# GLA score evacuation and the attention softmax normalisation (engine split and shared row-sum tiles)

A Trainium2 kernel in Tile, reviewed for correctness before it was run.

## The reference

~~~python
import math
import jax, jax.numpy as jnp
from jax import lax
import numpy as np
D_MODEL = 1024
BATCH = 1
SEQ = 512
DEPTH = 1
HEAD_DIM = 64
A_HEADS = 6
A_BRANCHES = ((128, 1), (512, 4), (2048, 16))
B_HEADS = 4
B_KEY_DIM = 32
B_VAL_DIM = 64
B_GATE_RANK = 16
B_GATE_TAU = 16.0
B_CHUNK = 16
C_HEADS = 6
C_BLOCK = 256
C_TOPK = 3
C_QCHUNK = 16
REL_BUCKETS = 32
REL_MAX_DIST = 2048
D_FF = 4 * D_MODEL
EPS = 1e-6
NEG_INF = -1e30
A_WIDTH = A_HEADS * HEAD_DIM
B_QK = B_HEADS * B_KEY_DIM
B_WIDTH = B_HEADS * B_VAL_DIM
C_WIDTH = C_HEADS * HEAD_DIM
MIX_WIDTH = A_WIDTH + B_WIDTH + C_WIDTH
IN_SIZES = (A_WIDTH, A_WIDTH, A_WIDTH, B_QK, B_QK, B_WIDTH, B_WIDTH, B_GATE_RANK, C_WIDTH, C_WIDTH, C_WIDTH)
IN_WIDTH = sum(IN_SIZES)
kernel_name = "hybrid_dilated_gla_moba_block"
def rmsnorm(x, w):
    xf = x.astype(jnp.float32)
    y = xf * lax.rsqrt(jnp.mean(xf * xf, axis=-1, keepdims=True) + EPS)
    return (y * w.astype(jnp.float32)).astype(x.dtype)
def rel_bucket(dist):
    n = jnp.maximum(dist, 0)
    exact = REL_BUCKETS // 2
    logv = jnp.log(jnp.maximum(n, 1).astype(jnp.float32) / exact) / math.log(REL_MAX_DIST / exact)
    large = jnp.minimum(exact + (logv * (REL_BUCKETS - exact)).astype(jnp.int32), REL_BUCKETS - 1)
    return jnp.where(n < exact, n, large)
def dilated_branch(q, k, v, bias_a, window, dilation):
    Bsz, S, H, Dh = q.shape
    L = S // dilation
    span = window // dilation
    blk = min(span, L)
    nb = -(-L // blk)
    Lp = nb * blk
    def sub(t):
        t = t.reshape(Bsz, L, dilation, H, Dh).transpose(0, 2, 1, 3, 4)
        t = jnp.pad(t, ((0, 0), (0, 0), (0, Lp - L), (0, 0), (0, 0)))
        return t.reshape(Bsz, dilation, nb, blk, H, Dh)
    def with_prev(t):
        prev = jnp.pad(t, ((0, 0), (0, 0), (1, 0), (0, 0), (0, 0), (0, 0)))[:, :, :-1]
        return jnp.concatenate([prev, t], axis=3)
    qb = sub(q)
    kc = with_prev(sub(k))
    vc = with_prev(sub(v))
    logits = jnp.einsum('brnqhe,brnkhe->brnhqk', qb, kc, preferred_element_type=jnp.float32) * (Dh ** -0.5)
    steps = jnp.arange(blk)[:, None] + blk - jnp.arange(2 * blk)[None, :]
    band = (steps >= 0) & (steps <= span)
    key_ok = (jnp.arange(nb)[:, None] * blk + jnp.arange(2 * blk)[None, :] - blk) >= 0
    mask = band[None] & key_ok[:, None, :]
    bias = bias_a[:, rel_bucket(steps * dilation)].astype(jnp.float32)
    logits = jnp.where(mask[None, None, :, None], logits + bias[None, None, None], NEG_INF)
    lse = jax.nn.logsumexp(logits, axis=-1)
    p = jnp.exp(logits - lse[..., None])
    out = jnp.einsum('brnhqk,brnkhe->brnqhe', p.astype(v.dtype), vc)
    out = out.reshape(Bsz, dilation, Lp, H, Dh)[:, :, :L].transpose(0, 2, 1, 3, 4).reshape(Bsz, S, H, Dh)
    lse = lse.transpose(0, 1, 2, 4, 3).reshape(Bsz, dilation, Lp, H)[:, :, :L].transpose(0, 2, 1, 3).reshape(Bsz, S, H)
    return out.astype(jnp.float32), lse
def dilated_attention(q, k, v, bias_a):
    outs, lses = [], []
    for window, dilation in A_BRANCHES:
        o, l = dilated_branch(q, k, v, bias_a, window, dilation)
        outs.append(o)
        lses.append(l)
    wts = jax.nn.softmax(jnp.stack(lses), axis=0)
    out = jnp.einsum('gbsh,gbshe->bshe', wts, jnp.stack(outs))
    return out.astype(q.dtype)
def gla(q, k, v, r, a_lr, w_a2, b_a, norm_w):
    f32 = jnp.float32
    Bsz, S, H, dk = q.shape
    dv = v.shape[-1]
    C = B_CHUNK
    N = S // C
    log_a = jax.nn.log_sigmoid((a_lr @ w_a2 + b_a).astype(f32)) / B_GATE_TAU
    def chunks(t):
        return t.astype(f32).reshape(Bsz, N, C, H, -1).transpose(0, 3, 1, 2, 4)
    qc = chunks(q) * (dk ** -0.5)
    kc = chunks(k)
    vc = chunks(v)
    b = jnp.cumsum(chunks(log_a.reshape(Bsz, S, H, dk)), axis=3)
    causal = jnp.tril(jnp.ones((C, C), dtype=bool))
    diff = b[..., :, None, :] - b[..., None, :, :]
    decay = jnp.exp(jnp.where(causal[:, :, None], diff, NEG_INF))
    attn = jnp.einsum('bhnic,bhnjc,bhnijc->bhnij', qc, kc, decay)
    o_intra = jnp.einsum('bhnij,bhnjv->bhniv', attn, vc)
    b_last = b[..., -1, :]
    u = jnp.einsum('bhnjc,bhnjv->bhncv', kc * jnp.exp(b_last[..., None, :] - b), vc)
    def step(state, inp):
        dec, uu = inp
        return dec[..., None] * state + uu, state
    _, s_prev = lax.scan(step, jnp.zeros((Bsz, H, dk, dv), f32),
                         (jnp.moveaxis(jnp.exp(b_last), 2, 0), jnp.moveaxis(u, 2, 0)))
    s_prev = jnp.moveaxis(s_prev, 0, 2)
    o_inter = jnp.einsum('bhnic,bhncv->bhniv', qc * jnp.exp(b), s_prev)
    o = (o_intra + o_inter).transpose(0, 2, 3, 1, 4).reshape(Bsz, S, H, dv)
    o = o * lax.rsqrt(jnp.mean(o * o, axis=-1, keepdims=True) + EPS)
    o = o.reshape(Bsz, S, H * dv) * norm_w.astype(f32) * jax.nn.silu(r.astype(f32))
    return o.astype(q.dtype)
def moba_attention(q, k, v, bias_c):
    f32 = jnp.float32
    Bsz, S, H, Dh = q.shape
    nblk = -(-S // C_BLOCK)
    Sp = nblk * C_BLOCK
    def pad(t):
        return jnp.pad(t, ((0, 0), (0, Sp - S), (0, 0), (0, 0))).transpose(0, 2, 1, 3)
    qp, kp, vp = pad(q), pad(k), pad(v)
    kb = kp.reshape(Bsz, H, nblk, C_BLOCK, Dh)
    vb = vp.reshape(Bsz, H, nblk, C_BLOCK, Dh)
    k_mean = jnp.mean(kb.astype(f32), axis=3)
    qblk = jnp.arange(Sp) // C_BLOCK
    past = jnp.arange(nblk)[None, :] < qblk[:, None]
    gate = jnp.where(past, jnp.einsum('bhsd,bhnd->bhsn', qp.astype(f32), k_mean), NEG_INF)
    topk = min(C_TOPK, nblk)
    _, idx = lax.top_k(gate, topk)
    valid = idx < qblk[None, None, :, None]
    n_q = Sp // C_QCHUNK
    qch = qp.reshape(Bsz, H, n_q, C_QCHUNK, Dh).transpose(2, 0, 1, 3, 4)
    idxch = idx.reshape(Bsz, H, n_q, C_QCHUNK, topk).transpose(2, 0, 1, 3, 4)
    valch = valid.reshape(Bsz, H, n_q, C_QCHUNK, topk).transpose(2, 0, 1, 3, 4)
    b_ix = jnp.arange(Bsz)[:, None, None, None]
    h_ix = jnp.arange(H)[None, :, None, None]
    scale = Dh ** -0.5
    nsel = topk * C_BLOCK
    def one_chunk(args):
        ci, qc_, idx_, val_ = args
        qpos = ci * C_QCHUNK + jnp.arange(C_QCHUNK)
        ksel = kb[b_ix, h_ix, idx_].reshape(Bsz, H, C_QCHUNK, nsel, Dh)
        vsel = vb[b_ix, h_ix, idx_].reshape(Bsz, H, C_QCHUNK, nsel, Dh)
        kpos = (idx_[..., None] * C_BLOCK + jnp.arange(C_BLOCK)).reshape(Bsz, H, C_QCHUNK, nsel)
        l_sel = jnp.einsum('bhqd,bhqkd->bhqk', qc_, ksel, preferred_element_type=f32) * scale
        l_sel = l_sel + bias_c[h_ix, rel_bucket(qpos[None, None, :, None] - kpos)].astype(f32)
        l_sel = jnp.where(jnp.repeat(val_, C_BLOCK, axis=-1), l_sel, NEG_INF)
        own = (ci * C_QCHUNK) // C_BLOCK
        kown = lax.dynamic_slice_in_dim(kp, own * C_BLOCK, C_BLOCK, axis=2)
        vown = lax.dynamic_slice_in_dim(vp, own * C_BLOCK, C_BLOCK, axis=2)
        d_own = qpos[:, None] - (own * C_BLOCK + jnp.arange(C_BLOCK))[None, :]
        l_own = jnp.einsum('bhqd,bhkd->bhqk', qc_, kown, preferred_element_type=f32) * scale
        l_own = jnp.where(d_own[None, None] >= 0, l_own + bias_c[:, rel_bucket(d_own)].astype(f32)[None], NEG_INF)
        p = jax.nn.softmax(jnp.concatenate([l_sel, l_own], axis=-1), axis=-1)
        out = (jnp.einsum('bhqk,bhqkd->bhqd', p[..., :nsel].astype(vsel.dtype), vsel)
               + jnp.einsum('bhqk,bhkd->bhqd', p[..., nsel:].astype(vown.dtype), vown))
        return out
    outs = lax.map(one_chunk, (jnp.arange(n_q), qch, idxch, valch))
    return outs.transpose(1, 0, 3, 2, 4).reshape(Bsz, Sp, H, Dh)[:, :S]
def hybrid_layer(x, norm1_w, w_in, w_a2, b_a, gla_norm_w, w_out, norm2_w, w_ff1, w_ff2, rel_bias):
    Bsz, S, _ = x.shape
    h = rmsnorm(x, norm1_w)
    proj = h @ w_in
    aq, ak, av, bq, bk, bv, br, ba, cq, ck, cv = jnp.split(proj, list(np.cumsum(IN_SIZES)[:-1]), axis=-1)
    def heads(t, n):
        return t.reshape(Bsz, S, n, -1)
    bias_a = rel_bias[:, :A_HEADS].T
    bias_c = rel_bias[:, A_HEADS:].T
    y_a = dilated_attention(heads(aq, A_HEADS), heads(ak, A_HEADS), heads(av, A_HEADS), bias_a)
    y_b = gla(heads(bq, B_HEADS), heads(bk, B_HEADS), heads(bv, B_HEADS), br, ba, w_a2, b_a, gla_norm_w)
    y_c = moba_attention(heads(cq, C_HEADS), heads(ck, C_HEADS), heads(cv, C_HEADS), bias_c)
    mix = jnp.concatenate([y_a.reshape(Bsz, S, A_WIDTH), y_b, y_c.reshape(Bsz, S, C_WIDTH)], axis=-1)
    x = x + mix @ w_out
    h2 = rmsnorm(x, norm2_w)
    x = x + jnp.square(jax.nn.relu(h2 @ w_ff1)) @ w_ff2
    return x
def setup_inputs(seed: int = 0) -> dict:
    key = jax.random.key(seed)
    ks = jax.random.split(key, 14)
    f32 = jnp.float32
    nrm = lambda k, shape, s: (jax.random.normal(k, shape, f32) * s)
    return {
        "x": nrm(ks[0], (BATCH, SEQ, D_MODEL), 1.0),
        "norm1_w": 1.0 + nrm(ks[1], (DEPTH, D_MODEL), 0.02),
        "w_in": nrm(ks[2], (DEPTH, D_MODEL, IN_WIDTH), D_MODEL ** -0.5),
        "gla_w_a2": nrm(ks[3], (DEPTH, B_GATE_RANK, B_QK), B_GATE_RANK ** -0.5),
        "gla_b_a": nrm(ks[4], (DEPTH, B_QK), 0.1),
        "gla_norm_w": 1.0 + nrm(ks[5], (DEPTH, B_WIDTH), 0.02),
        "w_out": nrm(ks[6], (DEPTH, MIX_WIDTH, D_MODEL), MIX_WIDTH ** -0.5),
        "norm2_w": 1.0 + nrm(ks[7], (DEPTH, D_MODEL), 0.02),
        "w_ff1": nrm(ks[8], (DEPTH, D_MODEL, D_FF), D_MODEL ** -0.5),
        "w_ff2": nrm(ks[9], (DEPTH, D_FF, D_MODEL), D_FF ** -0.5),
        "rel_bias": nrm(ks[10], (REL_BUCKETS, A_HEADS + C_HEADS), 0.2),
        "final_norm_w": 1.0 + nrm(ks[11], (D_MODEL,), 0.02),
    }
def reference(x, norm1_w, w_in, gla_w_a2, gla_b_a, gla_norm_w, w_out, norm2_w, w_ff1, w_ff2, rel_bias, final_norm_w):
    for i in range(DEPTH):
        x = hybrid_layer(x, norm1_w[i], w_in[i], gla_w_a2[i], gla_b_a[i], gla_norm_w[i], w_out[i],
                         norm2_w[i], w_ff1[i], w_ff2[i], rel_bias)
    return rmsnorm(x, final_norm_w)
_drawn_inputs = setup_inputs
def setup_inputs(seed=0):
    import zlib
    import numpy as np
    out = dict(_drawn_inputs(seed))
    spreads = {}
    factors = {'norm1_w': 3.58,
     'gla_b_a': 4.015,
     'gla_norm_w': 8.0,
     'norm2_w': 10.307,
     'final_norm_w': 8.026,
     'rel_bias': 3.944}
    for name, (base, spread) in spreads.items():
        noise = np.random.default_rng([zlib.crc32(name.encode()), seed]).standard_normal(out[name].shape)
        drawn = base * np.exp(spread * noise) if base else spread * noise
        out[name] = __import__('jax').numpy.asarray(drawn.astype(out[name].dtype))
    for name, factor in factors.items():
        out[name] = (out[name] * factor).astype(out[name].dtype)
    return out
~~~

## The kernel before

This version passed the check below.

Parts that the change does not touch are left out, as marked.

~~~python
import math
from contextlib import ExitStack
import numpy as np
import concourse.bass as bass
import concourse.tile as tile
from concourse import mybir
from concourse._compat import with_exitstack
F32 = mybir.dt.float32
F32R = mybir.dt.float32r
I32 = mybir.dt.int32
AF = mybir.ActivationFunctionType
OP = mybir.AluOpType
AX = mybir.AxisListType
S = 512
D = 1024
KT = D // 128
NT = S // 128
NB = S // 128
EPS = 1e-6
BIG = 1e30
LEVELS = (64, 32, 16, 8, 4, 2, 1)
KBS = ((2,), (1, 3), (0,))
KO = (3, 4, 0, 1, 2, 5, 6, 7)
TAU = 1.0 / 16.0
LC, LT, LW, LN, WARM = 1.0, 0.5, 1.0, 0.0, 9
SWITCH = 0.2
BIGS, SLOTS, WPAIRS = 25, 52, 5
NC = 4
O_ORDER = (0, 1, 3, 5, 2, 4, 6)
PRODUCTS = ((0, "X", True, ((0, 0),)), (1, "Y", True, ((0, 0),)), (3, "Z", True, ((1, 1),)), (5, "Z", False, ((0, 1),)),
            (2, "X", False, ((0, 1),)), (4, "X", False, ((1, 1),)), (6, "X", False, ((1, 0),)))
class Op:
    def __init__(self, eng, method, args, kw):
        self.eng, self.method, self.args, self.kw = eng, method, args, kw
        self.out = args[0]
        outs = [args[0]]
        inner = [a for a in list(args[1:]) + [v for k, v in kw.items() if k != "accum_out"] if isinstance(a, bass.AP)]
        if kw.get("accum_out") is not None:
            outs.append(kw["accum_out"])
        if method == "tensor_tensor_reduce":
            outs.append(inner.pop())
# ... lines 42 to 60 left out
        elif eng == "scalar":
            few = sum(a.shape[-1] == 1 and n > 4 for a in inner) + ("accum_out" in kw)
            self.cost = 0.09 + n / 1200 + 0.093 * few
        elif eng == "vector":
            many = method in ("tensor_scalar", "tensor_copy") and all(a.space == bass.MemoryType.SB for a in inner)
            rate = 0.52 if many else 6.25 if method == "reciprocal" else 1.04
            if method == "tensor_reduce":
                n = 512
# ... lines 69 to 84 left out
PE, ACT, DVE, POOL, SP = (Engine(n) for n in ("tensor", "scalar", "vector", "gpsimd", "sync"))
class Plan:
    LAT = 0.12
    def __init__(self, nc, resources):
        self.nc = nc
        self.clock = dict(tensor=0.0, scalar=0.0, vector=0.0, gpsimd=0.0, sync=0.0, dge=0.0, dma=0.0)
        self.ready = {}
        self.done = {}
        self.free = {k: [0.0] * n for k, n in resources.items()}
        self.streams = []
# ... lines 95 to 98 left out
    def fire(self, key, t=None):
        self.done[key] = self.now if t is None else t
    def give(self, res):
        self.free[res].append(self.now)
    def start(self, op, at):
        return max([self.clock[op.eng], at] + [self.ready.get(n, 0.0) for n in op.ins])
    def issue(self, op, at):
# ... lines 106 to 108 left out
        if op.mode:
            end += SWITCH * (self.mode not in (None, op.mode))
            self.mode = op.mode
        self.clock[op.eng] = end
# ... lines 113 to 127 left out
    def run(self):
        while self.streams:
            cand, moved = None, False
            for st in list(self.streams):
                while True:
                    if st["item"] is None:
                        try:
                            moved = True
                            self.now = st["sent"] if st["sent"] is not None else st["at"]
                            st["item"] = st["gen"].send(st["sent"])
                        except StopIteration:
# ... lines 139 to 141 left out
                    if isinstance(it, tuple):
# ... lines 143 to 147 left out
                        elif kind == "wait":
                            if key not in self.done:
                                break
                            st["at"] = max(st["at"], self.done[key])
                        else:
                            if not self.free[key]:
                                break
                            t = min(self.free[key])
# ... lines 156 to 177 left out
def hybrid_block_kernel(ctx: ExitStack, tc: tile.TileContext, xT_d, x_d, w0_d, wv_d, wqk_d, wo_d, w1_d, w2_d,
                        nw_d, ba_d, wa2_d, gw_d, fw_d, rb_d, oh_d, cst_d, lm_d, out_d):
    nc = tc.nc
    consts = ctx.enter_context(tc.tile_pool(name="consts", bufs=1))
    wp = ctx.enter_context(tc.tile_pool(name="wp", bufs=BIGS))
    sp = ctx.enter_context(tc.tile_pool(name="sp", bufs=1))
    dr = ctx.enter_context(tc.tile_pool(name="dr", bufs=1, space=bass.MemoryType.DRAM))
    ps = ctx.enter_context(tc.tile_pool(name="ps", bufs=2, space=bass.MemoryType.PSUM))
    ctx.enter_context(tc.manual_schedule())
    BANKS = dict(mm=2, s=2, pt=2, o=1, g=1)
    plan = Plan(nc, dict(BANKS, raw=3, rawv=5, rawo=8, w=WPAIRS, big=BIGS, raw2=3, part=5, lev=4, xp=2))
    spawn, fire, give = plan.spawn, plan.fire, plan.give
    late = dict(copy=LC, tt=LT)
    def slot(name, dt=F32, shape=(128, 512)):
        return sp.tile(list(shape), dt, name=name, tag="slot", bufs=SLOTS)
    def big(name, dt=F32, shape=(128, 1024)):
        return wp.tile(list(shape), dt, name=name, tag="big", bufs=BIGS)
    def small(name, shape):
        return sp.tile(list(shape), F32, name=name, tag="small_" + "_".join(map(str, shape)), bufs=16 if shape[1] <= 2 else 3)
    def bank(tag, name):
        return ps.tile([128, 512], F32, name=name, tag=tag, bufs=BANKS[tag])
# ... lines 199 to 205 left out
    nw = consts.tile([128, 2, KT], F32)
    nw2 = consts.tile([128, KT], F32)
    nnw = consts.tile([128, KT], F32)
    hsel = consts.tile([128, 4], F32)
    bav = consts.tile([128, 1], F32)
    ones = consts.tile([128, 128], F32)
    eps = consts.tile([128, 1], F32)
    rstd = consts.tile([128, NT], F32)
    nrstd = consts.tile([128, NT], F32)
# ... lines 215 to 221 left out
    tab = dr.tile([12, 640], F32, name="tab")
# ... lines 223 to 228 left out
    VB = {}
# ... lines 230 to 322 left out
    def x_sums():
        def block(t, m):
            return t[:, m * 256:(m + 1) * 256]
        def parts_of(n, src, scaled=True):
# ... lines 327 to 333 left out
            else:
                for m in range(4):
                    w_ = nw[:, 0, m:m + 1]
                    yield ACT.activation(block(hi, m), block(src, m), AF.Copy, scale=w_)
                    yield DVE.scalar_tensor_tensor(block(lo, m), block(src, m), w_, f32(block(hi, m)), op0=OP.mult, op1=OP.subtract)
            XS[n] = hi, lo
# ... lines 340 to 343 left out
        for m in range(4):
            yield ACT.activation(block(s, m), xT[4 + m][:, 256:], AF.Copy, scale=nnw[:, 4 + m:5 + m])
        for m in range(4):
            yield DVE.scalar_tensor_tensor(block(s, m), xT[m][:, 256:], nw[:, 0, m:m + 1], block(s, m), op0=OP.mult, op1=OP.add)
# ... lines 348 to 401 left out
    XS = {}
    units = [(i, c) for c in range(NC) for i in (1, 2)]
    quads = {}
    B = {}
# ... lines 406 to 425 left out
    def sums_ff(u, ip):
# ... lines 427 to 430 left out
        def made(n, t):
            B[u, n, ip] = t
            fire(("B", u, n, ip))
        def done(n):
            yield ("wait", ("cut", u, n, ip))
        def loaded_(n):
# ... lines 437 to 441 left out
        if u == units[0]:
# ... lines 443 to 450 left out
            made(4, b12)
            yield from done(3)
            yield from plus(t, (1, 1))
            made(2, t)
        else:
            b12 = None
            if u[0] == 1:
                b12 = yield from loaded_(4)
                b22 = yield from loaded_(5)
                made(5, b22)
                yield from done(0)
                yield from add(t, b12)
            else:
# ... lines 464 to 469 left out
            made(3, t)
            yield from done(3)
            yield from (add(t, b22) if b12 else plus(t, (1, 1)))
            made(2, t)
# ... lines 474 to 477 left out
            else:
                yield from done(5)
                yield from plus(b22, (0, 1))
                made(4, b22)
        yield from done(2)
        yield from plus(t, (1, 0))
        made(6, t)
# ... lines 485 to 513 left out
    def scaled_x(k):
        yield ("wait", ("x", k))
        for c in (slice(0, 256), slice(256, 512)) if k == 0 else (slice(0, 512),):
            yield ACT.activation(xh[k][:, c], xT[k][:, c], AF.Copy, scale=nw[:, 0, k:k + 1])
        fire(("xh", k))
        if k == 0:
# ... lines 520 to 533 left out
    def rsqrt(y, m, t):
        yield ACT.activation(y, m, AF.Ln)
        yield ACT.activation(y, y, AF.Exp, scale=-0.5)
        yield from newton(y, m, t)
    def load_small():
# ... lines 539 to 548 left out
    def row_scale():
# ... lines 550 to 554 left out
        yield [PE.matmul(rsp[:, 2 * t:2 * t + 2], ssx[:, t * 128:(t + 1) * 128], ones[:, :2], start=True, stop=True)
               for t in range(NT)]
        ss = small("ss", (128, NT))
        yield DVE.tensor_scalar(ss[:, :, None], rsp[:, :2 * NT].rearrange("p (t c) -> p t c", c=2)[:, :, :1], 1.0 / D, EPS,
                                op0=OP.mult, op1=OP.add)
        give("mm")
        yield ("wait", "consts")
        tmp = small("tmp4", (128, NT))
        yield from rsqrt(rstd, ss, tmp)
        yield DVE.tensor_scalar(nrstd, rstd, -1.0, None, op0=OP.mult)
# ... lines 565 to 591 left out
    G = {}
    gated = [0, 0]
    mf, mh, ml = [None] * 4, [None] * 4, [None] * 4
    MS = {}
    def mix_out(k, src, res):
# ... lines 597 to 604 left out
        def blocks(n):
            if n in (2, 3):
                MS[n] = []
                for _ in range(2):
                    yield ("take", "big")
                    t = big("ms", F32R)
                    MS[n].append([t[:, j * 256:(j + 1) * 256] for j in range(4)])
            elif n not in MS:
                MS[n] = [[t[:, j] for t in [slot("ms", F32R, (128, 2, 256)) for _ in range(2)] for j in range(2)] for _ in range(2)]
        if i < 4:
# ... lines 615 to 655 left out
    for r in ("s", "s", "o", "g", "pt", "pt"):
        plan.free[r].pop()
    def first():
        for k in range(KT):
            yield ("wait", ("xh", k))
            yield ("wait", ("wh", ("0", k)))
            wh, wl = loaded.pop(("0", k))
            for i, (xx, ww) in enumerate(((xh[k], wh), (xl[k], wh), (xh[k], wl))):
                if i:
                    yield ("wait", (("xl", k), ("w", ("0", k)))[i - 1])
                kw = dict(start=(k == 0 and i == 0), stop=(k == KT - 1 and i == 2))
                yield ([PE.matmul(acc_v[t][:, :272], xx[:, t * 128:(t + 1) * 128], ww[:, :272], **kw) for t in range(NT)]
                       + [PE.matmul(acc_q, ww[:, 272:400], xx, **kw), PE.matmul(acc_k, ww[:, 400:528], xx, **kw)])
            give_w()
            if k == 5:
                fire("first6")
        fire("first")
    def gla():
        yield ("wait", "first")
        yield ("wait", "rstd")
        yield ("wait", "consts")
        alr = small("alr", (128, NT, 16))
        for t in range(NT):
            yield DVE.tensor_scalar(alr[:, t, :], acc_v[t][:, 256:272], rstd[:, t:t + 1], None, op0=OP.mult)
        for t in range(NT):
            yield ACT.activation(vB[t // 2][:, t % 2, :], acc_v[t][:, :256], AF.Copy, scale=rstd[:, t:t + 1])
            give(("s", "s", "o", "g")[t])
        yield ("take", "g")
        alps = bank("g", "alps")
        yield [PE.transpose(alps[:16, t * 128:(t + 1) * 128], alr[:, t, :], ident) for t in range(NT)]
        yield DVE.tensor_copy(alT[:16], alps[:16, :])
        give("g")
        yield ("take", "o")
        zps = bank("o", "zps")
        yield PE.matmul(zps, wa2, alT, start=True, stop=True)
        ab = slot("ab")
        la = slot("la")
        yield ACT.activation(ab, zps, AF.Abs, bias=bav)
        yield DVE.tensor_scalar(la, zps, bav, 0.0, op0=OP.add, op1=OP.min)
        give("o")
        yield ("wait", "R")
        kB = slot("kB")
        yield DVE.tensor_tensor(kB, acc_k, R, op=OP.mult)
        give("pt")
        qB = slot("qB")
        yield DVE.scalar_tensor_tensor(qB, acc_q, 32.0 ** -0.5, R, op0=OP.mult, op1=OP.mult)
        give("pt")
        yield ACT.activation(ab, ab, AF.Exp, scale=-1.0)
        yield ACT.activation(ab, ab, AF.Ln, bias=1.0)
        yield DVE.tensor_tensor(la, la, ab, op=OP.subtract)
        b = slot("b")
        yield DVE.tensor_tensor_scan(b, smask, la, 0.0, op0=OP.mult, op1=OP.add)
        fire("b")
        attn = [slot(f"attn{h}", shape=(128, NB, 128)) for h in range(4)]
        lev = {}
        spawn(levels(b, kB, qB, lev), 1)
        spawn(carry(b, kB, qB), 2)
        for h in range(4):
            yield POOL.memset(attn[h], 0.0)
        for l0 in range(0, len(LEVELS), 2):
            pair = list(enumerate(LEVELS))[l0:l0 + 2]
            for li, _ in pair:
                yield ("wait", ("lev", li))
            lp = []
            for r in ("s", "s", "pt", "pt"):
                yield ("take", r)
                lp.append(bank(r, "lp"))
            ops = []
            for i, (li, L) in enumerate(pair):
                kq = lev.pop(li)
                for n in range(NB):
                    for h in range(4):
                        c = kq[32 * h:32 * h + 32, n * 128:(n + 1) * 128]
                        o = lp[h][:, i * 256 + n * 64:i * 256 + (n + 1) * 64]
                        ops.append(PE.matmul(o.rearrange("p (m l) -> p m l", l=L), c,
                                             c.rearrange("p (m l) -> p m l", l=2 * L)[:, :, L:], start=True, stop=True))
            yield ops
            for i, (li, L) in enumerate(pair):
                give("lev")
                m = 64 // L
                mk = lmask[:, li, :].rearrange("p (m l) -> p m l", l=L)[:, None, :, :].to_broadcast([128, NB, m, L])
                for h, r in enumerate(("s", "s", "pt", "pt")):
                    o4 = attn[h].rearrange("p n (m l) -> p n m l", l=2 * L)[:, :, :, L:]
                    src = lp[h][:, i * 256:i * 256 + 256].rearrange("p (n m l) -> p n m l", n=NB, l=L)
                    if L >= 32:
                        for j in range(m):
                            rows = slice(2 * L * j, 2 * L * j + L)
                            yield ACT.activation(o4[rows, :, j], src[rows, :, j], AF.Copy)
                    else:
                        yield DVE.copy_predicated(o4, mk, src)
                    if li == pair[-1][0]:
                        give(r)
        fire("attn")
        yield ("wait", "carry")
        eq, dv, smk = st["gla"]
        oB = [slot(f"oB{i}", shape=(128, 2, 256)) for i in range(2)]
        ops, op_ = [], []
        for i in range(2):
            yield ("take", "pt")
            op_.append(bank("pt", "op"))
        for n in range(1, NB):
            ops.append(PE.matmul(op_[n // 2][:, n % 2 * 256:n % 2 * 256 + 256], eq[:, n * 128:(n + 1) * 128], smk[n - 1],
                                 start=n < 3, stop=False, skip_group_check=True))
        for n in range(NB):
            for h in range(4):
                for c in (0, 64):
                    ops.append(PE.matmul(op_[n // 2][c:c + 64, n % 2 * 256 + h * 64:n % 2 * 256 + (h + 1) * 64],
                                         attn[h][:, n, c:c + 64], vB[n // 2][:, n % 2, h * 64:(h + 1) * 64],
                                         start=False, stop=h == 3, skip_group_check=True))
        yield ops
        for i in range(2):
            yield DVE.tensor_tensor(oB[i].rearrange("p t c -> p (t c)"), op_[i], dv[i].rearrange("p t c -> p (t c)"), op=OP.add)
            give("pt")
        yield ("wait", "G")
        for i in range(2):
            ov = oB[i].rearrange("p t (h v) -> p (t h) v", h=4)
            of = oB[i].rearrange("p t c -> p (t c)")
            sq = slot("sq")
            yield ACT.activation(sq, of, AF.Square)
            m8, y8, t8 = (small(x, (128, 8)) for x in ("m8", "y8", "t8"))
            yield DVE.tensor_reduce(m8, sq.rearrange("p (g v) -> p g v", v=64), axis=AX.X, op=OP.add)
            yield DVE.tensor_scalar(m8, m8, 1.0 / 64.0, EPS, op0=OP.mult, op1=OP.add)
            yield from rsqrt(y8, m8, t8)
            yield DVE.tensor_tensor(ov, ov, y8[:, :, None].to_broadcast([128, 8, 64]), op=OP.mult)
            yield DVE.tensor_tensor(oB[i], oB[i], G[i], op=OP.mult)
        for f in range(2):
            r = "pt"
            yield ("take", r)
            yp = bank(r, "yp")
            yield [PE.transpose(yp[:, t * 128:(t + 1) * 128], oB[t // 2][:, t % 2, f * 128:(f + 1) * 128], ident)
                   for t in range(NT)]
            spawn(mix_out(3 + f, yp, r), 1)
    def levels(b, kB, qB, lev):
        for li, L in enumerate(LEVELS):
            yield ("take", "lev")
            m = S // (2 * L)
            e = slot("e")
            kq = slot("kq")
            bv, ev, kv, qv, kqv = (x.rearrange("p (m l) -> p m l", l=2 * L) for x in (b, e, kB, qB, kq))
            ref = bv[:, :, L - 1:L].to_broadcast([128, m, L])
            yield DVE.tensor_tensor(ev[:, :, :L], ref, bv[:, :, :L], op=OP.subtract)
            yield DVE.tensor_tensor(ev[:, :, L:], bv[:, :, L:], ref, op=OP.subtract)
            yield ACT.activation(e, e, AF.Exp, scale=TAU)
            yield DVE.tensor_tensor(kqv[:, :, :L], kv[:, :, :L], ev[:, :, :L], op=OP.mult)
            yield DVE.tensor_tensor(kqv[:, :, L:], qv[:, :, L:], ev[:, :, L:], op=OP.mult)
            lev[li] = kq
            fire(("lev", li))
    def carry(b, kB, qB):
        bend = b.rearrange("p (n l) -> p n l", l=128)
        ek = slot("ek")
        yield DVE.tensor_tensor(ek.rearrange("p (n l) -> p n l", l=128), bend[:, :, 127:128].to_broadcast([128, NB, 128]),
                                 bend, op=OP.subtract)
        yield ACT.activation(ek, ek, AF.Exp, scale=TAU)
        yield DVE.tensor_tensor(ek, kB, ek, op=OP.mult)
        dec = small("dec", (128, NB))
        yield ACT.activation(dec[:, :, None], bend[:, :, 127:128], AF.Exp, scale=TAU)
        eq = slot("eq")
        yield ACT.activation(eq, b, AF.Exp, scale=TAU)
        yield DVE.tensor_tensor(eq, qB, eq, op=OP.mult)
        qk = slot("qk")
        yield DVE.tensor_tensor(qk, qB, kB, op=OP.mult)
        yield ("take", "g")
        ktp = bank("g", "ktp")
        yield ([PE.transpose(ktp[:, n * 128:(n + 1) * 128], ek[:, n * 128:(n + 1) * 128], ident) for n in range(NB - 1)]
               + [PE.matmul(ktp[:, 384 + n * 4:388 + n * 4], qk[:, n * 128:(n + 1) * 128], hsel, start=True, stop=True,
                            skip_group_check=True) for n in range(NB)])
        kend = slot("kend")
        dg = small("dg", (128, 16))
        yield ACT.activation(kend[:, :384], ktp[:, :384], AF.Copy)
        yield ACT.activation(dg, ktp[:, 384:400], AF.Copy)
# ... lines 826 to 850 left out
    def attention():
        yield ("wait", "tab")
        yield ("wait", "attn")
        for p in range(6):
# ... lines 855 to 860 left out
            P = []
# ... lines 862 to 864 left out
            for qbs in ((3, ), (2, 0, 1)) if p in (1, 2, 3, 4) else ((3,), (2, 0), (1,)):
# ... lines 866 to 868 left out
                    yield ("take", "s")
                    sps.append(bank("s", "sps"))
                    if apart:
                        yield ("take", "og"[e])
                        sps1.append(bank("og"[e], "sps"))
                ops, at, n0 = [], {}, 0
                for qb in qbs:
                    n = 128 * (qb + 1)
                    qs = slice(qb * 128, (qb + 1) * 128)
                    for e in range(2):
                        at[qb, e] = sps1[e][:, :n] if apart and qb == 1 else sps[e][:, n0:n0 + n]
                    for j, (qq, kk) in enumerate(((qh, kh), (ql, kh), (qh, kl))):
                        for e in range(2):
                            rows = slice(64 * e, 64 * e + 64)
                            ops.append(PE.matmul(at[qb, e], qq[rows, qs], kk[rows, :n], start=(j == 0), stop=(j == 2),
                                                 skip_group_check=True))
                    if not (apart and qb == 1):
                        n0 += n
                yield ops
                last = [x for x in qbs if not (apart and x == 1)][-1]
                for qb in qbs:
                    for e in range(2):
                        free = "og"[e] if apart and qb == 1 else "s" if qb == last else None
                        spawn(softmax(P[e][qb], at[qb, e], nb[e][:, 384 - 128 * qb:512], (p, e, qb), free), 1)
            give("big")
            give("big")
            if p == 5:
                give("w")
                fire("scores")
            for kbs in KBS:
                for e in range(2):
                    spawn(turn(P[e], kbs, (p, e)), 0)
    turns = []
    def turn(P, kbs, key):
        for qb in range(min(kbs), NB):
            yield ("wait", (*key, qb))
        yield ("take", "pt")
        pt = bank("pt", "ptp")
        n = 0
        off = {}
        ops = []
        for kb in kbs:
            off[kb] = n
            for qb in range(kb, NB):
                ops.append(PE.transpose(pt[:, n:n + 128], P[qb][:, kb * 128:(kb + 1) * 128], flip))
                n += 128
        yield ops
        if key[0] == 5:
            turns.append(key)
            if len(turns) == 6:
                fire("turns")
        spawn(turned(pt, n, off, kbs, key), 1)
    def values():
        for ps_ in ((0, 1), (2, 3), (4,), (5,)):
            for p in ps_:
                yield ("wait", ("v", p // 3, NT - 1))
                for kbs in KBS:
                    for e in range(2):
                        yield ("wait", ("th", p, e, kbs))
            pos = []
            for r in "og"[:len(ps_)]:
                yield ("take", r)
                pos.append(bank(r, "po"))
            ops = []
            for p, po in zip(ps_, pos):
                for kbs in KBS:
                    th = [st.pop(("th", p, e, kbs))[0] for e in range(2)]
                    n = 0
                    for kb in kbs:
                        w_ = slice(n, n + 512 - 128 * kb)
                        n = w_.stop
                        for e in range(2):
                            rows = slice(64 * e, 64 * e + 64)
                            v = vS[p // 3, kb][:, p % 3 * 128 + 64 * e:p % 3 * 128 + 64 * e + 64]
                            ops.append(PE.matmul(po[rows, 128 * kb:], v, th[e][:, w_], start=(kb == 2), stop=(kb == 0),
                                                 skip_group_check=True))
            yield ops
            for p, po, r in zip(ps_, pos, "og"):
                spawn(mix_out(p if p < 3 else p + 2, po, r), 1)
    def softmax(P, s, nb, key, last):
        mn, z, rz = (small(x, (128, 1)) for x in ("mn", "z", "rz"))
        yield DVE.tensor_tensor_reduce(P, s, nb, 1.0, 3e38, OP.add, OP.min, mn)
        if last:
            give(last)
        yield ACT.activation(P, P, AF.Exp, bias=mn, scale=-1.0, accum_out=z)
        yield DVE.reciprocal(rz, z)
        yield Any(DVE.tensor_scalar(P, P, rz, None, op0=OP.mult), ACT.activation(P, P, AF.Copy, scale=rz),
                  late=dict(vector=LN))
        fire(key)
    def turned(pt, n, off, kbs, key):
        th = slot("th")
        yield Any(ACT.activation(th[:, :n], pt[:, :n], AF.Copy), DVE.tensor_copy(th[:, :n], pt[:, :n]),
                  late=dict(vector=late["copy"]))
        give("pt")
        st["th", *key, kbs] = (th, off)
        fire(("th", *key, kbs))
    def dense(acc, w, ah, al, first, last, ks=range(8), cols=slice(0, 512), k0=0):
        wh, wl = w
        ks = list(ks)
        for i, k in enumerate(ks):
            w_ = slice((k0 + i) * 128, (k0 + i + 1) * 128)
            yield [PE.matmul(acc, ww[:, w_], xx[:, cols], start=(first and i + j == 0),
                             stop=(last and i == len(ks) - 1 and j == 2))
                   for j, (ww, xx) in enumerate(((wh, ah[k]), (wh, al[k]), (wl, ah[k])))]
    def v_out(n, q, acc):
        b_, targets = next((p[1], p[3]) for p in PRODUCTS if p[0] == n)
        blk, g = targets[0]
        t = 2 * blk + q
        if (g, t) not in vS:
            v = vS[g, t] = slot("v")
            yield ACT.activation(v, acc, AF.Copy, scale=rstd[:, t:t + 1])
            done = n == 6
        else:
            v = vS[g, t]
            yield DVE.scalar_tensor_tensor(v, acc, (nrstd if g else rstd)[:, t:t + 1], v, op0=OP.mult, op1=OP.add)
            done = True
        if n == 6:
            give("mm")
        elif n == 5:
            give("og"[q])
        else:
            fire(("vread", b_, q))
        if not done:
            return
        fire(("v", g, t))
        cs = slice(g * 128, g * 128 + 128)
        sg, rg = (x[:, t % 2, cs] for x in gates[t // 2])
        yield ("prio", 2)
        yield DVE.tensor_scalar(sg, v[:, 384:], -1.0, 80.0, op0=OP.mult, op1=OP.min)
        yield DVE.scalar_tensor_tensor(rg, v[:, 384:], -1.0, gw[:, cs], op0=OP.mult, op1=OP.mult)
        gated[t // 2] += 1
        if gated[t // 2] == 4:
            spawn(gate(t // 2), 2)
    def v_proj():
        gates.extend(tuple(slot(x, shape=(128, 2, 256)) for x in ("sg", "rg")) for _ in range(2))
        bk = {}
        yield ("wait", "rstd")
        yield ("wait", "consts")
        for n, b_, first_, _ in PRODUCTS:
            for q in range(2):
                if n == 0:
                    yield ("take", "mm")
                    bk["X", q] = bank("mm", "vps")
                elif n == 1:
                    yield ("take", "og"[q])
                    bk["Y", q] = bk["Z", q] = bank("og"[q], "vps")
                else:
                    key = ("vread", "Y" if n == 3 else b_, q)
                    yield ("wait", key)
                    plan.done.pop(key)
                acc = bk[b_, q]
                ts = slice(q * 128, q * 128 + 128)
                if n in (2, 3, 4, 5):
                    yield ("wait", ("xs", n))
                for ip in range(2):
                    yield ("wait", ("w", ("v", n, ip)))
                    wh, wl = loaded["v", n, ip]
                    for i in range(2):
                        m = 2 * ip + i
                        if n in (2, 3, 4, 5):
                            ah, al = (x[:, m * 256:(m + 1) * 256] for x in XS[n])
                        else:
                            k, tok = (m if n == 0 else 4 + m), (256 if n == 6 else 0)
                            ah, al = (x[k][:, tok:tok + 256] for x in (xh, xl))
                        ws = slice(i * 512, i * 512 + 512)
                        yield [PE.matmul(acc, aa[:, ts], ww[:, ws], start=first_ and m + j == 0, stop=(m == 3 and j == 2),
# ... lines 1035 to 1075 left out
    def gate(i):
        sg, rg = gates[i]
        y, d = (slot(x, shape=(128, 2, 256)) for x in ("y", "d"))
        yield ACT.activation(sg, sg, AF.Exp)
        yield ACT.activation(y, sg, AF.Ln, bias=1.0)
        yield ACT.activation(y, y, AF.Exp, scale=-1.0)
        yield DVE.scalar_tensor_tensor(d, sg, 1.0, y, op0=OP.add, op1=OP.mult)
        yield DVE.scalar_tensor_tensor(d, d, -2.0, y, op0=OP.add, op1=OP.mult)
# ... lines 1084 to 1092 left out
    def square_sum(t, half, cols=slice(0, 512), more=False):
        q = small("ssq", (128, 1))
        second = t in ssq
        if not second:
            ssq[t] = small("m", (128, 1))
        xs_ = x3[t, half][:, cols]
        if more or cols.start:
            yield DVE.tensor_tensor_reduce(slot("junk")[:, cols], xs_, xs_, 1.0, 0.0, OP.mult, OP.add, q)
        else:
            yield ACT.activation(slot("junk")[:, cols], xs_, AF.Square, accum_out=q)
        if second:
            yield ("wait", ("ssq0", t))
            plan.done.pop(("ssq0", t))
            yield DVE.scalar_tensor_tensor(ssq[t], q, 1.0 / D, ssq[t], op0=OP.mult, op1=OP.add)
            fire((("ssq0" if more else "ssq"), t))
# ... lines 1108 to 1110 left out
    def inv_rms(t, last=False):
        yield ("wait", ("ssq", t))
        plan.done.pop(("ssq", t))
        m = ssq.pop(t)
        y, tmp = (small(x, (128, 1)) for x in ("y", "tmp"))
        if last:
            yield ACT.activation(y, m, AF.Abs_reciprocal_sqrt)
        else:
            yield ACT.activation(y, m, AF.Ln)
            yield ACT.activation(y, y, AF.Exp, scale=-0.5)
        yield DVE.scalar_tensor_tensor(tmp, y, y, m, op0=OP.mult, op1=OP.mult)
        yield DVE.scalar_tensor_tensor(y, tmp, -3.0, y, op0=OP.add, op1=OP.mult)
# ... lines 1123 to 1142 left out
    def y_out(t, half, y):
# ... lines 1144 to 1146 left out
        else:
            yield ACT.activation(y0, x3[t, half], AF.Copy, scale=y)
        yield ("delay", 2.0)
        r = ("pt", "og"[half], "og"[half], "mm")[t]
# ... lines 1151 to 1159 left out
        for i, out in enumerate(yf[half, t // 2]):
            k = half * 4 + 2 * i
            if half == 0:
                for j in range(2):
                    yield ACT.activation(out[:, j, ts], src[2 * i + j], AF.Copy, scale=nw2[:, k + j:k + j + 1])
            else:
                yield DVE.tensor_tensor(out[:, :, ts], pt[:, i * 256:i * 256 + 256].rearrange("p (k t) -> p k t", t=128),
# ... lines 1167 to 1213 left out
    def out_proj():
        bk = {}
        def part(n, q, ms):
            b_ = {1: "Y", 3: "Z", 5: "Z"}.get(n, "X")
            if ms[0] == 0:
# ... lines 1219 to 1227 left out
                else:
                    key = ("oread", b_, q)
                    yield ("wait", key)
                    plan.done.pop(key)
            acc = bk[b_, q]
            ts = slice(q * 128, q * 128 + 128)
# ... lines 1234 to 1273 left out
    A = {}
    FIRST = dict(X=("s", "s"), Y=("pt", "pt"), Z=("mm", "mm"))
    TAGS = {1: dict(X=("mm", "mm"), Y=("pt", "pt"), Z=("s", "s")), 2: dict(X=("o", "g"), Y=("pt", "pt"), Z=("s", "s"))}
# ... lines 1277 to 1350 left out
    def last_add(q, acc, cols, end):
        t = 2 + q
        yield DVE.tensor_tensor(x3[t, 0][:, cols], x3[t, 0][:, cols], acc[:, cols], op=OP.add)
        if end is None:
            fire("begun")
            return
        spawn(square_sum(t, 0, cols, not end), -1)
        if end:
            spawn(final(t, 0), -1)
            fire("last x")
    def add(c, i, q, acc):
        n, b_, _, targets = PRODUCTS[i]
        for blk, half in targets:
# ... lines 1364 to 1366 left out
            yield DVE.tensor_tensor(x3[t, half], x3[t, half], acc, op=OP.subtract if half and b_ == "X" else OP.add)
            if c == NC - 1 and not any((blk, half) in p[3] for p in PRODUCTS[i + 1:]):
                spawn(square_sum(t, half), -1 if n == 6 else 0)
                if t in ssq:
                    spawn(final(t, half), -1 if n == 6 else 0)
                else:
                    spawn(weighted(t, half), 9)
        if not any(p[1] == b_ for p in PRODUCTS[i + 1:]):
            give(TAGS[2][b_][q])
        fire(("read", (2, c), b_, q))
# ... lines 1377 to 1385 left out
    def final(t, half):
# ... lines 1387 to 1395 left out
        if t == 2:
            yield ACT.activation(x0, x0, AF.Copy, scale=y)
            yield SP.dma_start(out_d[ts, a], x0)
        for h, s in ((half, a), (1 - half, b)) if t < 2 else ((half, a),) if t > 2 else ():
# ... lines 1400 to 1404 left out
        xw = st.pop(("xw", t))
        yield ACT.activation(xw, xw, AF.Copy, scale=y)
        yield (SP if t < 3 else ACT).dma_start(out_d[ts, b], xw)
    fw = None
    def load_fw():
# ... lines 1410 to 1413 left out
        yield SP.dma_start(fw, bass.AP(tensor=fw_d.tensor, offset=fw_d.offset, ap=[[0, 128], [1, 1024]]))
        yield ACT.activation(fw, fw, AF.Copy, scale=-0.5)
        fire("fw")
    def ffn():
        def unit(u):
# ... lines 1419 to 1423 left out
            for o, (n, b_, first_, _) in enumerate(PRODUCTS):
                for q in range(2):
# ... lines 1426 to 1428 left out
                    else:
                        yield ("wait", ("read", u, b_, q))
                        plan.done.pop(("read", u, b_, q))
                    acc = bk[b_, q]
                    halves = u == units[-1] and n == 6 and q == 1
                    for ip in range(2):
# ... lines 1435 to 1438 left out
                        for i in range(2):
# ... lines 1440 to 1447 left out
                            else:
                                ws = slice(i * 512, i * 512 + 512)
                                ts = slice(q * 128, q * 128 + 128)
                                for j, (aa, ww) in enumerate(((ah, wh), (al, wh), (ah, wl))):
                                    ops.append(PE.matmul(acc, aa[:, i, ts], ww[:, ws], start=begin and j == 0, stop=end and j == 2,
                                                         skip_group_check=True))
                            if not halves:
                                yield ops
                        if q:
# ... lines 1457 to 1459 left out
                    if halves:
# ... lines 1461 to 1463 left out
                        for cols in (slice(0, 256), slice(256, 512)):
# ... lines 1465 to 1467 left out
                            for ip in range(2):
                                ah, al = A[c, n, ip]
                                wh, wl = loaded[u, n, ip]
                                yield [PE.matmul(to[:, cols], aa[:, i, ts], ww[:, i * 512 + cols.start:i * 512 + cols.stop],
                                                 start=(not cols.start and ip + i + j == 0), stop=(ip + i == 2 and j == 2),
                                                 skip_group_check=True)
                                       for i in range(2) for j, (aa, ww) in enumerate(((ah, wh), (al, wh), (ah, wl)))]
# ... lines 1475 to 1505 left out
    def start():
# ... lines 1507 to 1509 left out
        nc.scalar.preload_act_table_set("natural_log_exp_and_others")
        plan.clock["scalar"] += 1.3
        yield DVE.memset(ones, 1.0)
        yield DVE.memset(eps, EPS)
# ... lines 1514 to 1535 left out
    spawn(values(), 0)
    plan.run()
def _bucket(n):
    n = np.maximum(n, 0)
# ... lines 1540 to 1565 left out
def kernel(x, norm1_w, w_in, gla_w_a2, gla_b_a, gla_norm_w, w_out, norm2_w, w_ff1, w_ff2, rel_bias, final_norm_w):
# ... lines 1567 to 1595 left out
    for name, arr in ins.items():
        arr = np.ascontiguousarray(arr)
        arrays[f"in_{name}"] = arr
        args.append(nc.dram_tensor(f"in_{name}", arr.shape, mybir.dt.from_np(arr.dtype), kind="ExternalInput").ap())
    args.append(nc.dram_tensor("out_0", (512, 1024), F32, kind="ExternalOutput").ap())
# ... lines 1601 to 1605 left out
~~~

## The change

The change moves one more GLA decay level off the vector engine: at L = 16 the diagonal blocks start on partitions 0, 32, 64 and 96, so plain ScalarE copies can replace a predicated copy. It also pairs the two heads of each attention tile. Their row sums land in two columns of one `[128, 2]` tile, so a single VectorE `reciprocal` serves both heads. Each softmax then scales its own probabilities by its own column of the shared reciprocal.

~~~diff
--- before.py
+++ after.py
@@ -736,9 +736,9 @@
                 mk = lmask[:, li, :].rearrange("p (m l) -> p m l", l=L)[:, None, :, :].to_broadcast([128, NB, m, L])
                 for h, r in enumerate(("s", "s", "pt", "pt")):
                     o4 = attn[h].rearrange("p n (m l) -> p n m l", l=2 * L)[:, :, :, L:]
                     src = lp[h][:, i * 256:i * 256 + 256].rearrange("p (n m l) -> p n m l", n=NB, l=L)
-                    if L >= 32:
+                    if L >= 16:
                         for j in range(m):
                             rows = slice(2 * L * j, 2 * L * j + L)
                             yield ACT.activation(o4[rows, :, j], src[rows, :, j], AF.Copy)
                     else:
@@ -945,14 +945,23 @@
             yield ops
             for p, po, r in zip(ps_, pos, "og"):
                 spawn(mix_out(p if p < 3 else p + 2, po, r), 1)
     def softmax(P, s, nb, key, last):
-        mn, z, rz = (small(x, (128, 1)) for x in ("mn", "z", "rz"))
+        mn = small("mn", (128, 1))
+        p, side, qb = key
+        if ("z", p, qb) not in st:
+            st["z", p, qb] = small("z", (128, 2)), small("rz", (128, 2))
+        z, rz = st["z", p, qb]
         yield DVE.tensor_tensor_reduce(P, s, nb, 1.0, 3e38, OP.add, OP.min, mn)
         if last:
             give(last)
-        yield ACT.activation(P, P, AF.Exp, bias=mn, scale=-1.0, accum_out=z)
-        yield DVE.reciprocal(rz, z)
+        yield ACT.activation(P, P, AF.Exp, bias=mn, scale=-1.0, accum_out=z[:, side:side + 1])
+        fire(("z", *key))
+        yield ("wait", ("z", p, 1 - side, qb))
+        if ("rz", p, qb) not in plan.done:
+            fire(("rz", p, qb))
+            yield DVE.reciprocal(rz, z)
+        rz = rz[:, side:side + 1]
         yield Any(DVE.tensor_scalar(P, P, rz, None, op0=OP.mult), ACT.activation(P, P, AF.Copy, scale=rz),
                   late=dict(vector=LN))
         fire(key)
     def turned(pt, n, off, kbs, key):
~~~

## The check

The check is the build for the chip, then a run in the instruction-level simulator with its race detector on. The run must end, and the outputs must be finite and agree with the reference within bounds. The ways it can end:

A. it passes
B. a data race: two accesses to the same memory (SBUF, PSUM or DRAM) that nothing orders, a PSUM bank conflict among them
C. a semaphore race: a wait that different increments can meet, or an increment or clear that is not ordered with a wait and can change what the wait sees
D. deadlock or hang: instructions wait on each other for ever, whether the build finds the cycle, the simulator stops, or the run times out
E. NaN or inf turns up in an output or on the way
F. wrong values: finite, but they differ from the reference by more than the check allows
G. a read of memory that was never written or still holds another tile's data, or an access out of bounds
H. the build refuses the kernel: no space, an operand or instruction that the hardware rules do not allow, or a check of the builder such as low-precision accumulation
I. the chip stops the program with an error

## The review, before the run

**GLA levels, L = 16.**
- `m = 64 // 16 = 4`, and `rows = slice(32 * j, 32 * j + 16)`. The starts are 0, 32, 64 and 96 with 16 partitions each, so they stay quadrant aligned.
- `o4[rows, :, j]` and `src[rows, :, j]` are both `[16, 4, 16]`. The copied region (keys in the first half of each 2L group, queries in the second) matches what the L = 64 and L = 32 copies already do. Safe.
- The pair (16, 8) now has ScalarE and VectorE reading one `lp[h]` bank. The Trainium skill's PSUM page says such reads collide if they overlap in time. Tile serialises same-bank accesses of two engines within a tensor, and the passing version already read `zps` from both engines. Safe.
- The L = 8 `copy_predicated` overlaps the L = 16 columns of `attn[h]`. That is an ordinary tracked write after write, as L = 32 against L = 16 was before. `give(r)` still comes after the last reader of the pair.

**Softmax, row sums.**
- `accum_out=z[:, side:side + 1]` writes disjoint columns. `fire(("z", *key))` runs only after the exp has been issued.
- Each side waits on `("z", p, 1 - side, qb)`, so the reciprocal reads two written columns. Both sides are spawned in the same `for e in range(2)` loop, so the wait is always met and the stream plan has no cycle.
- `mn` stays private to each softmax.

**Slots.** The `[128, 2]` tag has 16 buffers. Each pair uses two tiles and there are 24 pairs, so eight pairs can be open. Pressure on `[128, 1]` falls from three tiles per softmax to one. The new tag may take a few hundred bytes per partition beside 52 slots of 2 KiB and 25 of 4 KiB, so space is a small risk.

**Softmax, the reciprocal.** This is the place that deserves the least trust:

`if ("rz", p, qb) not in plan.done: fire(("rz", p, qb)); yield DVE.reciprocal(rz, z)`

The key is fired before the reciprocal is yielded, and a yielded operation is only a candidate until `run` picks it. The partner finds the key in `plan.done`, skips the branch and offers `Any(DVE.tensor_scalar(P, P, rz, ...), ACT.activation(P, P, AF.Copy, scale=rz))`. It never waits for the reciprocal to be issued.

The planner does not close the gap. `start` uses `self.ready.get(n, 0.0)`, so an unwritten `rz` counts as ready at time zero.

With numbers: let the second exp end at T.
- The partner's wait makes its `at` about T, its `P` has been ready for longer, and the ScalarE clock is T. Its scale can start at T.
- The reciprocal needs `z`, ready at about T plus `LAT` = 0.12, and must also wait for the VectorE clock, which the large `tensor_tensor_reduce` operations keep busy.
- If selection prefers the earliest start, which the omitted lines of `run` probably do, the scale goes first. On a tie, the earlier-spawned stream may still win.

For a pass, the reciprocal must win in all 24 pairs. No visible line enforces that.

If the scale is emitted first, Tile sees a read of `rz` with no earlier writer. The later reciprocal then becomes a write after read, so automatic dependencies preserve the wrong order instead of repairing it. The scale reads a `[128, 2]` slot that was never written, or one that still belongs to an older `z` or `rz`. The second case is refused outright, and the builder might object first.

The old code had no such gap, because each stream issued its own `reciprocal` before its own scale. `square_sum` shows the needed pattern: the second user waits on `("ssq0", t)`.

**Numerics.** A reciprocal of two columns gives the same values as two reciprocals of one. No concern.

Chances: A 16%, B 2%, C 1%, D 5%, E 11%, F 4%, G 50%, H 10%, I 1%.

Forecast: G

## The result

The version read memory that it had not written, or went out of bounds.

~~~text
RuntimeError: Attempt to read data for sbuf tensor rz_1154 (id: 211) accessed memory that's uninitialized
~~~

## The repair

A later version passed the same check. Against the failing version:

~~~diff
--- before.py
+++ after.py
@@ -951,21 +951,24 @@
         if ("z", p, qb) not in st:
             st["z", p, qb] = small("z", (128, 2)), small("rz", (128, 2))
         z, rz = st["z", p, qb]
         yield DVE.tensor_tensor_reduce(P, s, nb, 1.0, 3e38, OP.add, OP.min, mn)
         if last:
             give(last)
         yield ACT.activation(P, P, AF.Exp, bias=mn, scale=-1.0, accum_out=z[:, side:side + 1])
         fire(("z", *key))
         yield ("wait", ("z", p, 1 - side, qb))
-        if ("rz", p, qb) not in plan.done:
+        if ("z", p, qb) in st:
+            st.pop(("z", p, qb))
+            yield DVE.reciprocal(rz, z)
             fire(("rz", p, qb))
-            yield DVE.reciprocal(rz, z)
+        else:
+            yield ("wait", ("rz", p, qb))
         rz = rz[:, side:side + 1]
         yield Any(DVE.tensor_scalar(P, P, rz, None, op0=OP.mult), ACT.activation(P, P, AF.Copy, scale=rz),
                   late=dict(vector=LN))
         fire(key)
     def turned(pt, n, off, kbs, key):
         th = slot("th")
         yield Any(ACT.activation(th[:, :n], pt[:, :n], AF.Copy), DVE.tensor_copy(th[:, :n], pt[:, :n]),
                   late=dict(vector=late["copy"]))
         give("pt")
~~~

## Why

The key `("rz", p, qb)` did two jobs in the failing version. It said "someone has claimed the reciprocal", and the partner also took it to mean "the reciprocal is there". It was fired too early for the second job:

`if ("rz", p, qb) not in plan.done:`
`fire(("rz", p, qb))`
`yield DVE.reciprocal(rz, z)`

The softmax functions are generators. Code before a `yield` runs when the stream is advanced to its next item. The yielded operation is then only an offer, which the loop in `run` may issue now or after other streams' operations. So `fire` marks the key done while the reciprocal has not been emitted.

The order of events for one pair `(p, qb)` is as follows.
1. Both sides issue their exp and fire `("z", p, side, qb)`. Both pass `yield ("wait", ("z", p, 1 - side, qb))`.
2. One side finds the key absent, fires it, and offers the reciprocal.
3. The other side finds the key in `plan.done`, skips the branch, and offers its `Any(DVE.tensor_scalar(P, P, rz, ...), ACT.activation(P, P, AF.Copy, scale=rz))`.
4. Both offers are open at once. The planner's time model does not hold the scale back, because `self.ready.get(n, 0.0)` gives an `rz` that no operation has produced the time 0.0. The reciprocal must wait for VectorE and for `z`. The scale can take ScalarE if VectorE is busy.
5. In at least one pair the scale is issued first and reads an `rz` that nothing has written.

The kernel runs under `tc.manual_schedule()`, and dependencies are drawn from the order in which instructions are created. A read emitted before its writer gets no wait on it. The later reciprocal is ordered after the read instead. That gives the message about `rz_1154`: its bytes were uninitialized when read.

A missing half of `z` is not an alternative explanation. The reciprocal writes both columns of `rz`, so an unwritten `rz` means the reciprocal had not come before the read.

The repair separates the two jobs. The claim is now the entry in `st`: `if ("z", p, qb) in st:` followed by `st.pop(("z", p, qb))`, before the `yield`, so only one side issues the reciprocal. Completion is `fire(("rz", p, qb))`, moved after `yield DVE.reciprocal(rz, z)`, so it runs only once that operation has been issued and the generator resumed. The new `else: yield ("wait", ("rz", p, qb))` makes the partner stop until then. Its scale is therefore always emitted after the write, and the automatic dependency becomes a true read after write.

This cures the fault; it does not merely silence the check. Nothing was pre-filled, and the passing run has the same tiles and the same single reciprocal per pair.

The pop cannot make the partner allocate a second set of tiles. It happens only after the partner's `("z", ...)` key has fired, and by then the partner already holds `z` and `rz`.

Moving `fire` alone, while keeping the `plan.done` test, would order each side's scale after some reciprocal. It could also let both sides issue one (not run).

The rest of the change stayed in the version that passed: `L >= 16`, the `[128, 2]` tiles and the `accum_out` column slices. None of them had to change to cure the failure, although sharing `rz` between two streams is what made the order matter.

The evidence does not settle which pair, or which engine's form of the scale, came first. The selection rule in `run` is among the lines left out, and the tile number is not counted to a pair here.

## On a chip

Harm is likely on a chip too: the scale would multiply `P` by whatever bytes lay in the `rz` slot, giving wrong or non-finite attention with no error. This rests on the code's emission order and on dependencies following that order; no skill page describes what an unwritten SBUF slot holds.

## The review in hindsight

The review named the cause and chose the right letter. The deciding step was "The key is fired before the reciprocal is yielded, and a yielded operation is only a candidate until `run` picks it." It followed this with the check that the planner does not close the gap: `self.ready.get(n, 0.0)` makes an unwritten tile ready at time zero. It then saw that automatic dependencies would "preserve the wrong order instead of repairing it", which is why Tile could not rescue the kernel.

It marked the selection rule in `run` as unknown ("probably"), which was fair, since those lines are left out. It also observed that "the reciprocal must win in all 24 pairs", so one pair going the other way was enough to fail. The pattern it pointed to, the wait on `("ssq0", t)` in `square_sum`, is the shape the repair took. No real flaw bears on the forecast.

## What to carry to other kernels

When two generator streams share one result that either may produce, and nothing else keeps the reader behind the producer, keep the mark "claimed" and the mark "produced" separate: set the claim before the `yield` of the producer, fire completion after it, and make the other stream wait on completion. Check what the scheduler's time model gives for a tile nobody has written; a default of 0.0 means it will not hold a reader back. Automatic dependencies follow the order of emission, so a reader emitted before its writer gets no wait on it.
